# A change to a kernel

A Trainium2 kernel in Tile. Each change is traced through the code before it is run; then its result is given, and at the end why.

## The inputs

From the reference program:

~~~python
D_MODEL = 1024
BATCH = 1
SEQ = 1024
DEPTH = 1
DEC_BATCH = 8
DEC_SEQ = 1
PAST_LEN = 256
PAGE_SIZE = 128
N_HEADS = 8
KV_HEADS = 2
HEADS_PER_GROUP = N_HEADS // KV_HEADS
HEAD_DIM = 64
ROPE_DIM = HEAD_DIM // 4
ROPE_THETA = 500000.0
CMP_BLOCK = 32
CMP_STRIDE = 16
CMP_HIDDEN = 256
SEL_BLOCK = 64
N_SEL = 16
WINDOW = 512
Q_BLOCK = 128
FORCED_SCORE = 1e6
CONV_WIDTH = D_MODEL // 2
CONV_K = 3
ATTN_WIDTH = N_HEADS * HEAD_DIM
KV_WIDTH = KV_HEADS * HEAD_DIM
N_BRANCH = 2
SPLIT_SIZES = (ATTN_WIDTH, 6 * KV_WIDTH, 3 * N_HEADS, ATTN_WIDTH, 3 * CONV_WIDTH, CONV_WIDTH, N_BRANCH * D_MODEL)
IN_WIDTH = sum(SPLIT_SIZES)
RMS_EPS = 1e-6
kernel_name = "nsa_shortconv_gated_hybrid_step"
_drawn_inputs = setup_inputs
def setup_inputs(seed: int = 0) -> dict:
    key = jax.random.key(seed)
    ks = jax.random.split(key, 24)
    n_pages = PAST_LEN // PAGE_SIZE
    n_phys = (5 * DEC_BATCH * n_pages) // 4
    wbuf = min(WINDOW, PAST_LEN)
    f32 = jnp.float32
    def nrm(k, shape, s):
        return jax.random.normal(k, shape, f32) * s
    page_table = jax.random.permutation(ks[0], n_phys)[:DEC_BATCH * n_pages].reshape(DEC_BATCH, n_pages).astype(jnp.int32)
    return {
        "x_prompt": nrm(ks[1], (BATCH, SEQ, D_MODEL), 1.0),
        "x_sample": nrm(ks[2], (DEC_BATCH, DEC_SEQ, D_MODEL), 1.0),
        "cache_kv_pages": nrm(ks[3], (DEPTH, n_phys, PAGE_SIZE, 4, KV_HEADS, HEAD_DIM), 1.0),
        "state_win_kv": nrm(ks[4], (DEPTH, DEC_BATCH, wbuf, 2, KV_HEADS, HEAD_DIM), 1.0),
        "state_conv": nrm(ks[5], (DEPTH, DEC_BATCH, CONV_K - 1, CONV_WIDTH), 1.0),
        "page_table": page_table,
        "c_prompt": nrm(ks[6], (BATCH, D_MODEL), 1.0),
        "c_sample": nrm(ks[7], (DEC_BATCH, D_MODEL), 1.0),
        "w_ada": nrm(ks[8], (DEPTH, D_MODEL, 3 * D_MODEL), 0.5 * D_MODEL ** -0.5),
        "b_ada": nrm(ks[9], (DEPTH, 3 * D_MODEL), 0.01),
        "g_pre": 1.0 + nrm(ks[10], (DEPTH, D_MODEL), 0.02),
        "g_post": 1.0 + nrm(ks[11], (DEPTH, D_MODEL), 0.02),
        "w_in": nrm(ks[12], (DEPTH, D_MODEL, IN_WIDTH), D_MODEL ** -0.5),
        "pe_cmp": nrm(ks[13], (DEPTH, 2, CMP_BLOCK, HEAD_DIM), 0.02),
        "w_cmp1": nrm(ks[14], (DEPTH, 2, CMP_BLOCK * HEAD_DIM, CMP_HIDDEN), (CMP_BLOCK * HEAD_DIM) ** -0.5),
        "w_cmp2": nrm(ks[15], (DEPTH, 2, CMP_HIDDEN, HEAD_DIM), CMP_HIDDEN ** -0.5),
        "conv_w": nrm(ks[16], (DEPTH, CONV_K, CONV_WIDTH), CONV_K ** -0.5),
        "w_br_a": nrm(ks[17], (DEPTH, ATTN_WIDTH, D_MODEL), ATTN_WIDTH ** -0.5),
        "w_br_b": nrm(ks[18], (DEPTH, CONV_WIDTH, D_MODEL), CONV_WIDTH ** -0.5),
        "w_out": nrm(ks[19], (DEPTH, D_MODEL, D_MODEL), D_MODEL ** -0.5),
    }
def setup_inputs(seed=0):
    import zlib
    import numpy as np
    out = dict(_drawn_inputs(seed))
    spreads = {}
    factors = {'b_ada': 2.808, 'g_post': 8.0, 'pe_cmp': 8.0}
    for name, (base, spread) in spreads.items():
        noise = np.random.default_rng([zlib.crc32(name.encode()), seed]).standard_normal(out[name].shape)
        drawn = base * np.exp(spread * noise) if base else spread * noise
        out[name] = __import__('jax').numpy.asarray(drawn.astype(out[name].dtype))
    for name, factor in factors.items():
        out[name] = (out[name] * factor).astype(out[name].dtype)
    return out
~~~

## The kernel

This version passes the check below. Parts that the changes do not touch are left out, as marked.

~~~python
from contextlib import ExitStack
import numpy as np
import concourse.bass as bass
import concourse.tile as tile
from concourse import mybir
from concourse.masks import make_identity
import concourse._compat as _compat
def _quiet(msg, *args, **kwargs):
    pass
_compat.warn_once_per_call_stack = _quiet
bass.log.warn_once_per_call_stack = _quiet
F32 = mybir.dt.float32
# ... lines 13 to 15 left out
OP = mybir.AluOpType
AX = mybir.AxisListType
PSUM = bass.MemoryType.PSUM
D = 1024
T = 1024
NS = 8
TT = T + NS
CH = TT // 3
KT = D // 128
# ... lines 25 to 27 left out
EPS = 1.0e-6
def constants():
# ... lines 30 to 34 left out
    rope = np.stack([np.concatenate([co, co]), np.concatenate([-si, si])]).astype(np.float32)
# ... lines 36 to 59 left out
    return dict(k_rope=rope, k_big=big, k_smp=smsk.astype(np.float32), k_sel=sel)
def build(tc, I, O, stop=None, dbg=None):
# ... lines 62 to 65 left out
def _build(ctx, tc, nc, I, O, stop, dbg):
    def pool(name, side=None, ctx_=ctx, bufs=1):
        return ctx_.enter_context(tc.tile_pool(name=name, bufs=bufs, side=side, reuse_waits="tile"))
    def dma(out, in_):
        return nc.sync.dma_start(out, in_)
    V, A, P, PE = nc.vector, nc.scalar, nc.gpsimd, nc.tensor
# ... lines 72 to 74 left out
    def bank(tag):
        return psum.tile([128, 512], F32, name="ps" + tag, tag=tag, bufs=NB[tag])
    def f32(ap):
        return ap.bitcast(F32)
    def mm(out, lhsT, rhs, start, stop):
        PE.matmul(out, lhsT, rhs, start=start, stop=stop, skip_group_check=True)
    def copy(eng, out, in_):
        if eng is A:
            A.activation(out, in_, AF.Copy)
        else:
            eng.tensor_copy(out, in_)
    def sub(eng, out, a, b):
        eng.tensor_tensor(out=out, in0=a, in1=b, op=OP.subtract)
    ident = cst.tile([128, 128], F32, name="ident")
    make_identity(nc, ident)
    kbig = cst.tile([128, 768 + 120 + 1], F32, name="kbig")
    ksmp = cst.tile([64, 264], F32, name="ksmp")
    ksel = cst.tile([19, 153], F32, name="ksel")
    msk, cmsk, pmod = kbig[:, 0:768], kbig[:, 768:888], kbig[:, 888:889]
    prmT = cst.tile([128, 52], F32, name="prmT")
    cA = cst.tile([128, KT, 18], F32R, name="cA")
    cB = cst.tile([128, KT, 18], F32R, name="cB")
    mhalf = cst.tile([128, 1], F32, name="mhalf")
# ... lines 98 to 112 left out
    Hh = hp.tile([128, KT, TT], F32R, name="Hh")
    Hl = hp.tile([128, KT, TT], F32R, name="Hl")
    w_in = I["w_in"][0].rearrange("(k p) c -> p k c", p=128)
    class Weights:
# ... lines 117 to 121 left out
        def add(self, shape, srcs):
# ... lines 123 to 130 left out
        def load(self):
            if self.nl >= len(self.items) or self.nl >= self.nsp + 3:
                return
            shape, srcs = self.items[self.nl]
            t = wp.tile([128] + list(shape), F32, name="wraw", tag="wraw", bufs=3)
            for dst, src in srcs:
                dma(dst(t), src)
            self.raw[self.nl] = t
            self.nl += 1
        def do_split(self):
            n = self.nsp
            if n >= len(self.items) or n >= self.nr + 3:
                return
            self.load()
            shape, _ = self.items[n]
            r = self.raw.pop(n)
            h = wp.tile([128] + list(shape), F32R, name="wh", tag="wh", bufs=3)
            l = wp.tile([128] + list(shape), F32R, name="wl", tag="wl", bufs=3)
            copy(self.hi, h, r)
            sub(self.lo, l, r, h)
            self.split[n] = (h, l)
            self.nsp += 1
            self.load()
        def get(self):
            while self.nsp <= self.ng:
                self.do_split()
            r = self.split.pop(self.ng)
            self.ng += 1
            return r
        def release(self):
            self.nr += 1
            self.do_split()
    W = Weights()
    w1 = [I["w_cmp1"][0, i].rearrange("(k p) c -> p k c", p=128) for i in range(2)]
    def w1_items(kind):
        for j in range(8):
            W.add((2, 256), [(lambda t: t, w1[kind][:, 2 * j:2 * j + 2, :])])
    kvc = lambda k: [(KV0 + 128 * k, 128)]
    W.add_cols(kvc(0))
    W.add_cols(kvc(1))
    w1_items(0)
    W.add_cols(kvc(2))
    w1_items(1)
    for k in (3, 4, 5):
        W.add_cols(kvc(k))
    for j in range(4):
        W.add_cols([(Q0 + 64 * j, 64), (Q0 + 64 * (j + 4), 64)])
    def proj(evac, M=128):
        ws = [W.get(), W.get()]
        for c in range(3):
            acc = bank("acc")
            cs = slice(c * CH, (c + 1) * CH)
            for k in range(KT):
                wh, wl = ws[k // 4]
                o = acc[:M, :CH]
                mm(o, wh[:, k % 4, :], Hh[:, k, cs], k == 0, False)
                mm(o, wh[:, k % 4, :], Hl[:, k, cs], False, False)
                mm(o, wl[:, k % 4, :], Hh[:, k, cs], False, k == KT - 1)
                if c == 2 and k == 3:
                    W.release()
                if k < KT - 1:
                    yield (c, k)
            if c == 2:
                W.release()
            evac(c, acc[:M, :CH], cs)
            yield (c, KT - 1)
    def run(gen, hooks=None):
# ... lines 198 to 363 stand in the diff
    for j in range(2):
        src = I["page_table"]
        dma(pti[64 * j:64 * j + 64, :], bass.AP(tensor=src.tensor, offset=src.offset + j, ap=[[0, 64], [2, NS]]))
    copy(V, ptf, pti)
    V.tensor_scalar(ptf, ptf, 64.0, pmod, op0=OP.mult, op1=OP.add)
    for i, (mul, add) in enumerate(((4.0, 0.0), (4.0, 1.0), (2.0, 1.0))):
        for par in range(2):
            V.tensor_scalar(pif[:, i, :, par], ptf, 2.0 * mul, par * mul + add, op0=OP.mult, op1=OP.add)
    copy(V, idx, pif)
    cache = I["cache_kv_pages"][0]
    rows1 = cache.rearrange("n p k g d -> (n p k) (g d)")
    rows2 = cache.rearrange("n p (h k) g d -> (n p h) (k g d)", h=2)
    def gather(out, s, what):
        for par in range(2):
            nc.gpsimd.indirect_dma_start(
                out=out[:, par], out_offset=None, in_=rows2 if what == 2 else rows1,
                in_offset=bass.IndirectOffsetOnAxis(ap=idx[:, what, s, par:par + 1], axis=0))
# ... lines 381 to 401 stand in the diff
        pt = bank("T")
        for t in range(4):
            PE.transpose(pt[:, t * 128:(t + 1) * 128], raw[:, (t0 + t) * 128:(t0 + t + 1) * 128], ident)
        kvt = rp.tile([128, 4, 128], F32, name="kvt", tag="kvt", bufs=2)
        p4 = pt.rearrange("p (t c) -> p t c", t=4)
        if kind < 4 or hf == 1:
            copy(A, kvt, p4)
            if kind < 4:
                dst = O["kv_rows_prompt"][0, 0, t0 * 128:(t0 + 4) * 128, kind].rearrange(
                    "(t p) g d -> p t (g d)", p=128)
            else:
                dst = O["win_kv_prompt"][0, 0, :, kind - 4].rearrange("(t p) g d -> p t (g d)", p=128)
            dma(dst, kvt)
        if kind in (3, 5):
            v = VS[(kind - 3) // 2]
            pg = pt.rearrange("p (t g d) -> p t g d", t=4, g=2)
            hi = v[:, t0:t0 + 4, :, 0:64]
            copy(A, hi, pg)
            sub(V, v[:, t0:t0 + 4, :, 64:128], pg, hi)
    def sample_rows(kind):
        raw = raws[kind]
        pt = bank("T")
        PE.transpose(pt[:NS, 0:128], raw[:, T:TT], ident)
        copy(V, kvs[:, kind, :], pt[:NS, 0:128])
        if kind in (2, 4):
            copy(V, kn[:, kind // 2 - 1, :], raw[:, T:TT])
    def make_keys(kind):
        b = kind // 2 - 1
        raw = raws[kind]
        for g in range(2):
            r, o = slice(64 * g, 64 * g + 64), slice(64 - 64 * g, 128 - 64 * g)
            copy(A, KS[b][g][r, :], raw[r, 0:T])
            sub(V, KS[b][g][o, :], raw[r, 0:T], KS[b][g][r, :])
    NC = 386
    X = [xp.tile([128, 387, 8], F32R, name=f"X{i}") for i in range(2)]
    for t in X:
        V.memset(f32(t[:, 386]), 0.0)
    xf = xp.tile([128, 64, 8], F32, name="xf")
    w2r = xp.tile([128, 2, 2, 64], F32, name="w2r")
    w2h = xp.tile([128, 2, 2, 64], F32R, name="w2h")
    w2l = xp.tile([128, 2, 2, 64], F32R, name="w2l")
    hidp = {}
    G = {}
    def gathers(kind, s0, s1):
        for s in range(s0, s1):
            if s % 2 == 0:
                G[kind, s // 2] = xp.tile([128, 2, 2, 128], F32, name="G", tag="G", bufs=4)
            gather(G[kind, s // 2][:, s % 2], s, kind)
# ... lines 450 to 452 left out
    def x_sample(kind, s0):
        pt = bank("S")
        g2 = xp.tile([128, 2, 2, 128], F32, name="G2", tag="G2", bufs=1)
        for g in range(2):
            copy(A, g2[:, :, g, :].rearrange("p s (a d) -> p s a d", a=2),
                 G[kind, s0 // 2][:, :, :, 64 * g:64 * g + 64])
        for i in range(4):
            PE.transpose(pt[:, i * 128:(i + 1) * 128], g2[:, i // 2, i % 2, :], ident)
        split_x(slice(128 + 32 * s0, 128 + 32 * s0 + 64), pt.rearrange("p (c m) -> p c m", m=8))
    def x_prompt(kind, g):
        raw = raws[kind]
# ... lines 464 to 469 left out
    def compress1(kind):
        hidp[kind] = [bank("S"), bank("S")]
        for j in range(8):
            wh, wl = W.get()
            for jj in range(2):
                kt = 2 * j + jj
                c0, m = kt // 8, kt % 8
# ... lines 477 to 485 left out
    def compress_act(kind):
# ... lines 487 to 493 left out
        for hh in range(2):
# ... lines 495 to 501 left out
            V.tensor_scalar(y, ps[:, 0:NC], b[:, 0:1], 0.5, op0=OP.add, op1=OP.mult)
            V.scalar_tensor_tensor(y, t, 1.0, y, op0=OP.add, op1=OP.mult)
            copy(A, sh[:, hh, :], y)
            sub(V, sl[:, hh, :], y, sh[:, hh, :])
        sil[kind] = (sh, sl)
    def compress2(kind):
        sh, sl = sil[kind]
        ps = bank("T")
        for hh in range(2):
            wh, wl = (w[:, hh].rearrange("p a d -> p (a d)") for w in (w2h, w2l))
            mm(ps[:, 0:384], wh, sh[:, hh, 0:384], hh == 0, False)
            mm(ps[:, 0:384], wh, sl[:, hh, 0:384], False, False)
            mm(ps[:, 0:384], wl, sh[:, hh, 0:384], False, hh == 1)
        if kind == 0:
            for g in range(2):
                r, o = slice(64 * g, 64 * g + 64), slice(64 - 64 * g, 128 - 64 * g)
                src = ps[r, 64 * g:64 * g + 64]
                copy(V, kc[r, g, :], src)
                sub(V, kc[o, g, :], src, kc[r, g, :])
            copy(V, kcs, ps[:, 128:384])
        else:
            v = xp.tile([64, 2, 2, 64], F32, name="cv", tag="cv", bufs=1)
            for i in range(2):
                copy(V, v[:, :, i, :], ps[0:64, 0:128].rearrange("p (g c) -> p g c", g=2))
            vsm = xp.tile([128, 256], F32, name="cvs", tag="cvs", bufs=1)
            copy(A, vsm, ps[:, 128:384])
            pt = bank("T")
            for g in range(2):
                PE.transpose(pt[:, g * 64:g * 64 + 64], v[:, g].rearrange("p i c -> p (i c)"), ident[:64, :64])
            for i in range(2):
                PE.transpose(pt[:, 128 + i * 128:256 + i * 128], vsm[:, i * 128:(i + 1) * 128], ident)
            V.memset(f32(vc), 0.0)
            for g in range(2):
                src = pt[:, g * 64:g * 64 + 64]
                copy(V, vc[:, g, 0:64], src)
                sub(V, vc[0:64, g, 64:128], src[0:64], vc[0:64, g, 0:64])
            copy(V, vcs, pt[:, 128:384].rearrange("p (i c) -> p i c", i=2))
    def q_evac(j):
        def evac(c, acc, cs):
            A.activation(QO[:, j, cs], acc, AF.Copy, scale=-0.125)
            rope(QO[:, j, cs], c, cs)
# ... lines 543 to 556 stand in the diff
        x_prompt(1, 0)
        x_prompt(1, 1)
        x_pe(1)
    run(proj(kv_evac(2)), {(0, 1): lambda: h2(), (0, 2): lambda: compress2(0),
                           (0, 4): lambda: x_sample(1, 0), (1, 0): lambda: x_sample(1, 2),
                           (1, 4): lambda: x_sample(1, 4), (2, 0): lambda: x_sample(1, 6),
                           (2, 2): lambda: rows_out(1, 0), (2, 4): lambda: rows_out(1, 1),
                           (2, 6): lambda: sample_rows(1)})
    compress1(1)
    compress_act(1)
    make_keys(2)
    gen = proj(kv_evac(3))
# ... lines 569 to 575 stand in the diff
    def h4():
# ... lines 577 to 583 stand in the diff
    dma(gr, w_in[:, :, G0:G0 + 24])
    V.memset(f32(g56), 0.0)
    V.memset(f32(g24), 0.0)
    copy(V, g56[:, :, 0:24], gr)
    copy(V, g24[:, :, 0:24], gr)
    sub(V, g56[:, :, 32:56], gr, g56[:, :, 0:24])
    run(proj(q_evac(0)), {(0, 2): lambda: rows_out(5, 0), (0, 6): lambda: rows_out(5, 1),
                          (1, 0): lambda: sample_rows(5)})
    gz = gp.tile([56, TT], F32, name="gz")
    for c in range(3):
        acc = bank("acc")
        cs = slice(c * CH, (c + 1) * CH)
        for k in range(KT):
            mm(acc[:56, :CH], g56[:, k, :], Hh[:, k, cs], k == 0, False)
            mm(acc[:56, :CH], g24[:, k, :], Hl[:, k, cs], False, k == KT - 1)
        copy(A, gz[:, cs], acc[:56, :CH])
    def gates():
        pt = bank("T")
        for t in range(8):
            PE.transpose(pt[:, t * 56:(t + 1) * 56], gz[:, t * 128:(t + 1) * 128], ident[:56, :56])
        gt = gp.tile([128, 8, 56], F32, name="gt", tag="gt", bufs=1)
        copy(V, gt, pt[:, 0:448].rearrange("p (t c) -> p t c", t=8))
        V.tensor_tensor(out=gate, in0=gt[:, :, 0:24], in1=gt[:, :, 32:56], op=OP.add)
        A.activation(gate, gate, AF.Tanh, scale=0.5)
        V.tensor_scalar(gate, gate, 0.5, 0.5, op0=OP.mult, op1=OP.add)
        pt = bank("T")
        PE.transpose(pt[:NS, 0:56], gz[:, T:TT], ident[:56, :56])
        copy(V, gt[:NS, 0, :], pt[:NS, 0:56])
        V.tensor_tensor(out=gsm, in0=gt[:NS, 0, 0:24], in1=gt[:NS, 0, 32:56], op=OP.add)
        A.activation(gsm, gsm, AF.Tanh, scale=0.5)
        V.tensor_scalar(gsm, gsm, 0.5, 0.5, op0=OP.mult, op1=OP.add)
        for s in range(NS):
            dma(gsr[8 * s:8 * s + 8, :], gsm[s:s + 1, :].rearrange("o (h b) -> o h b", b=3))
        dma(O["kv_rows_sample"][0, :, 0].rearrange("s k g d -> s (k g d)"), kvs[:, 0:4, :].rearrange("s k c -> s (k c)"))
        dma(O["win_kv_sample"][0, :, 256].rearrange("s k g d -> s (k g d)"),
            kvs[:, 4:6, :].rearrange("s k c -> s (k c)"))
# ... lines 620 to 626 stand in the diff
    if stop == "q":
        att.close()
        return
    wba = I["w_br_a"][0].rearrange("(h j p) c -> h p j c", h=2, p=64)
    wbb = I["w_br_b"][0].rearrange("(k p) c -> p k c", p=128)
    wada = I["w_ada"][0].rearrange("(k p) c -> p k c", p=128)
    CONV = (CC0, CX0, CB0, CG0)
    for f in range(4):
        for c0 in CONV:
            W.add_cols([(c0 + 128 * f, 128)])
    for f in range(KT):
        W.add_cols([(GB0 + 128 * f, 128)])
        W.add((4, 128), [(lambda t: t, wbb[:, :, 128 * f:128 * f + 128])])
    for b in range(2):
        for k in range(KT):
            W.add((1, 512), [(lambda t: t, wada[:, k:k + 1, 2048 + 512 * b:2560 + 512 * b])])
    for j in range(4):
        W.add_cols([(ZA0 + 64 * j, 64), (ZA0 + 64 * (j + 4), 64)])
    for f in range(KT):
        W.add_cols([(GA0 + 128 * f, 128)])
# ... lines 647 to 655 stand in the diff
        u = sp.tile([128, TT + 2], F32, name="u", tag="u", bufs=1)
        wt = [prmT[:, 8 + 4 * j + f:9 + 4 * j + f] for j in range(3)]
        def e_cc(c, acc, cs):
            if c == 0:
                V.memset(u[:, 0:2], 0.0)
            copy(A, u[:, 2 + cs.start:2 + cs.stop], acc)
        def e_cx(c, acc, cs):
            us = u[:, 2 + cs.start:2 + cs.stop]
            V.tensor_tensor(out=us, in0=acc, in1=us, op=OP.mult)
            n = CH if c < 2 else CH - NS
            o = y[:, cs.start:cs.start + n]
            V.tensor_scalar(o, u[:, cs.start:cs.start + n], wt[0], None, op0=OP.mult)
            for j in (1, 2):
                V.scalar_tensor_tensor(o, u[:, cs.start + j:cs.start + j + n], wt[j], o, op0=OP.mult, op1=OP.add)
            if c == 2:
                o = y[:, T:TT]
                st = scT[:, f].rearrange("p (s j) -> p s j", j=2)
                V.tensor_scalar(o, st[:, :, 0], wt[0], None, op0=OP.mult)
                V.scalar_tensor_tensor(o, st[:, :, 1], wt[1], o, op0=OP.mult, op1=OP.add)
                V.scalar_tensor_tensor(o, u[:, T + 2:TT + 2], wt[2], o, op0=OP.mult, op1=OP.add)
                pt = bank("T")
                PE.transpose(pt[:10, 0:128], u[:, T:TT + 2], ident)
# ... lines 678 to 680 left out
        def e_cg(c, acc, cs):
            t = sp.tile([128, 512], F32, name="ct", tag="tmp", bufs=1)[:, 0:CH]
            A.activation(t, acc, AF.Tanh, scale=0.5)
            V.scalar_tensor_tensor(t, t, 1.0, acc, op0=OP.add, op1=OP.mult)
            V.scalar_tensor_tensor(y[:, cs], t, 0.5, y[:, cs], op0=OP.mult, op1=OP.mult)
        for e in (e_cc, e_cx, e_cb, e_cg):
            yield from proj(e)
# ... lines 688 to 707 left out
    WMAX = {0: 64, 1: 1024, 2: 640}
# ... lines 709 to 730 left out
    def a_steps(u):
        hh, lo = None, None
        u.P = ap.tile([128, 4, WMAX[u.br]], F32, name=f"P{u.br}", tag=f"P{u.br}", bufs=1)
        u.mx = ap.tile([128, 4, 2], F32, name="mx", tag="mx", bufs=3)
        u.sm = ap.tile([128, 8], F32, name="sm", tag="sm", bufs=3)
        if u.br == 0:
            K = kc[:, u.g, :]
        else:
            K = KS[u.br - 1][u.g]
        k0 = u.blocks[0] * 128
        r = slice(64 * u.g, 64 * u.g + 64)
        for j in range(4):
            hh, lo = QT[u.i]
            for ci, (o, n, m) in enumerate(u.ch):
# ... lines 745 to 750 left out
                if ci == len(u.ch) - 1:
                    A.activation(u.P[:, j, 0:u.n], u.P[:, j, 0:u.n], AF.Exp, bias=u.mx[:, j, ci:ci + 1], scale=-1.0,
                                 accum_out=u.sm[:, j:j + 1])
# ... lines 754 to 768 left out
    def b_steps(u):
# ... lines 770 to 787 left out
        for n, kb in enumerate(u.blocks):
# ... lines 789 to 800 left out
        if u.br == 2:
            o = OB.pop(key)
            r = slice(64 * u.g, 64 * u.g + 64)
            tmp = ap.tile([128, 512], F32, name="ot", tag="tmp", bufs=1)[0:64].rearrange("p (j q) -> p j q", j=4)
# ... lines 805 to 822 left out
    for n in range(len(units) + LAG):
# ... lines 824 to 842 left out
                next(lb)
                ib += 1
            advance(share)
        for _ in lb:
            pass
        for _ in la:
            pass
    for _ in filler:
        pass
    actx.close()
    att.close()
    if dbg is not None and "o" in dbg:
        dma(O["dq"], QO)
        for f in range(3):
            dma(O["dy"][f], YB[f])
# ... lines 858 to 871 stand in the diff
        if n % 24 == 8 and n // 24 < 3:
            f = n // 24
            copy(A, YH[:, f, :], YB[f])
            sub(V, YL[:, f, :], YB[f], YH[:, f, :])
# ... lines 876 to 886 stand in the diff
        V.memset(qd, 0.0)
        V.memset(qa, 0.0)
        for g in range(2):
            r = slice(64 * g, 64 * g + 64)
            src = QO[r, :, T:TT].rearrange("p j s -> p s j")
            copy(V, qa[r].rearrange("p (s h) -> p s h", h=8)[:, :, 4 * g:4 * g + 4], src)
            for s in range(NS):
                copy(V, qd[r, s, 8 * s + 4 * g:8 * s + 4 * g + 4], QO[r, :, T + s])
        yield
        os_ = bank("O")[:, 0:64]
        def softmax(ps, n, mask, gcol):
            p = sp.tile([64, 264], F32, name="sP", tag="sP", bufs=2)
            st = sp.tile([64, 4], F32, name="st", tag="st", bufs=2)
            if mask is not None:
                V.tensor_tensor_reduce(out=p[:, :n], in0=ps, in1=mask, scale=1.0, scalar=0.1 * BIG,
                                       op0=OP.add, op1=OP.min, accum_out=st[:, 0:1])
                src = p[:, :n]
            else:
                V.tensor_reduce(out=st[:, 0:1], in_=ps, axis=AX.X, op=OP.min)
                src = ps
            A.activation(p[:, :n], src, AF.Exp, bias=st[:, 0:1], scale=-1.0, accum_out=st[:, 1:2])
# ... lines 908 to 911 left out
        def transposed(p):
            pt = bank("T")
            for i in range(2):
                PE.transpose(pt[:, 64 * i:64 * i + 64], p[:, 128 * i:128 * i + 128], ident[:64, :64])
            t = sp.tile([128, 2, 64], F32, name="sPT", tag="sPT", bufs=2)
            copy(V, t, pt[:, 0:128].rearrange("p (i r) -> p i r", i=2))
            return t
        ps = bank("S")[:64, 0:256]
        mm(ps, qa, kcs, True, True)
        p = softmax(ps, 256, ksmp[:, 0:256], 0)
# ... lines 922 to 924 left out
        for i in range(2):
            mm(os_, vcs[:, i, :], pT[:, i, :], i == 0, False)
        yield
        for b in range(2):
# ... lines 929 to 959 left out
            mm(os_, kvs[:, 3 + 2 * b, :], pn, False, False)
            for s in range(NS):
                for i in range(2):
                    mm(os_[:, 8 * s:8 * s + 8], vals[s][:, i, 128:256], pT[:, i, 8 * s:8 * s + 8], False,
# ... lines 964 to 966 left out
        for g in range(2):
            r = slice(64 * g, 64 * g + 64)
            copy(V, QO[r, :, T:TT].rearrange("p j s -> p s j"),
                 os_[r].rearrange("p (s h) -> p s h", h=8)[:, :, 4 * g:4 * g + 4])
    def branch_mm(acc, w, Xh, Xl, cs):
        wh, wl = w
        for k in range(4):
            mm(acc, wh[:, k, :], Xh[:, k, cs], k == 0, False)
            mm(acc, wh[:, k, :], Xl[:, k, cs], False, False)
            mm(acc, wl[:, k, :], Xh[:, k, cs], False, k == 3)
    steps = sample_steps()
    for f in range(KT):
        def e_gb(c, acc, cs):
            A.activation(M[:, f, cs], acc, AF.Tanh, scale=0.5)
        for c, k in proj(e_gb):
            if k in (3, 7):
                next(steps, None)
        w = W.get()
        for c in range(3):
            acc = bank("acc")[:, :CH]
            cs = slice(c * CH, (c + 1) * CH)
            branch_mm(acc, w, YH, YL, cs)
            V.scalar_tensor_tensor(M[:, f, cs], M[:, f, cs], 1.0, acc, op0=OP.add, op1=OP.mult)
        W.release()
    for _ in steps:
        pass
    sctx.close()
    bctx.close()
    ggp = pool("ggp", "left")
    GG = ggp.tile([128, D], F32, name="GG")
    GS = ggp.tile([NS, D], F32, name="GS")
    ogctx = ExitStack()
    op_ = pool("og", "left", ogctx)
# ... lines 1000 to 1006 stand in the diff
    gps = tp.tile([128, D], F32, name="gps")
    src = I["g_post"]
    dma(gps, bass.AP(tensor=src.tensor, offset=src.offset, ap=[[0, 128], [1, D]]))
    for b in range(2):
        acc = bank("acc")
        for k in range(KT):
            wh, wl = W.get()
            mm(acc[:18, :], cA[:, k, :], wh[:, 0, :], k == 0, False)
            mm(acc[:18, :], cB[:, k, :], wl[:, 0, :], False, k == KT - 1)
            W.release()
        copy(A, gm[0:18, 512 * b:512 * b + 512], acc[:18, :])
    for b in range(2):
        cs = slice(512 * b, 512 * b + 512)
        ps = bank("S")
        mm(ps, ksel[:, 9:137], gm[:, cs], True, True)
        V.tensor_tensor(out=GG[:, cs], in0=ps, in1=gps[:, cs], op=OP.mult)
        ps = bank("S")
        mm(ps[:NS, :], ksel[:, 137:145], gm[:, cs], True, True)
        V.tensor_tensor(out=GS[:, cs], in0=ps[:NS, :], in1=gps[:NS, cs], op=OP.mult)
    for j in range(4):
        def e_za(c, acc, cs):
            t = tp.tile([128, CH], F32, name="zt", tag="zt", bufs=2)
            A.activation(t, acc, AF.Tanh, scale=0.5)
            V.scalar_tensor_tensor(t, t, 1.0, acc, op0=OP.add, op1=OP.mult)
            V.scalar_tensor_tensor(t, t, 0.5, QO[:, j, cs], op0=OP.mult, op1=OP.mult)
            copy(A, OAh[:, j, cs], t)
            sub(V, OAl[:, j, cs], t, OAh[:, j, cs])
        for _ in proj(e_za):
            pass
    tctx.close()
    qctx.close()
    sgp = pool("sgp", "left", ogctx)
    sg = sgp.tile([128, KT, TT], F32, name="sg")
    for f in range(KT):
        def e_ga(c, acc, cs):
            A.activation(sg[:, f, cs], acc, AF.Tanh, scale=0.5)
        for _ in proj(e_ga):
            pass
    hctx.close()
    wo = pool("wo", "right")
# ... lines 1047 to 1066 left out
    def finish(ps, n, x, g, dst):
        sq = ob.tile([128, 512], F32, name="sq", tag="sq", bufs=1)
# ... lines 1069 to 1072 left out
        V.tensor_tensor(out=st[:n, 2:3], in0=st[:n, 0:1], in1=st[:n, 1:2], op=OP.add)
        V.tensor_scalar(st[:n, 2:3], st[:n, 2:3], 1.0 / D, EPS, op0=OP.mult, op1=OP.add)
        P.tensor_tensor(out=st[:n, 3:4], in0=st[:n, 2:3], in1=mhalf[:n], op=OP.pow)
# ... lines 1076 to 1086 left out
    xsm = ob.tile([NS, D], F32, name="xsm")
    dma(xsm, I["x_sample"][:, 0, :])
    ps = [bank("S"), bank("S")]
    for h in range(2):
        cs = slice(512 * h, 512 * h + 512)
# ... lines 1092 to 1098 left out
        ps = [bank("T"), bank("T")]
# ... lines 1100 to 1103 left out
    def split_m(t):
        ts = slice(128 * t, 128 * t + 128)
# ... lines 1106 to 1118 left out
        ps = [bank(tag), bank(tag)]
# ... lines 1120 to 1131 left out
_OUTS = {'y_prompt': (1, 1024, 1024), 'y_sample': (8, 1, 1024), 'kv_rows_prompt': (1, 1, 1024, 4, 2, 64),
# ... lines 1133 to 1135 left out
def kernel(**inputs):
# ... lines 1137 to 1141 left out
    I = {n: nc.dram_tensor(n, a.shape, mybir.dt.from_np(a.dtype), kind="ExternalInput").ap()
         for n, a in arrays.items()}
    O = {n: nc.dram_tensor(n, s, F32, kind="ExternalOutput").ap() for n, s in _OUTS.items()}
# ... lines 1145 to 1148 left out
~~~

## The check

Each version is built for the chip and then run in the instruction-level simulator with its race detector on. The run must end, and the outputs must be finite and agree with the reference within bounds. A version can fail by a data race, a semaphore race, a deadlock, NaN or inf, wrong values, a read of memory that it has not written, or a refusal by the build. The simulator fills memory that was never written with NaN and refuses most reads of bytes that still belong to an earlier tile. Tile gives a tile its slot at its first write; tiles of one tag take their slots in the order in which the code first writes them, while other ready work may be reordered; a deadlock over slots is found when the kernel is built.

## Change 1, to the kernel above

~~~diff
--- before.py
+++ after.py
@@ -198,166 +198,196 @@
         for ck in gen:
             if hooks and ck in hooks:
                 hooks[ck]()
-    with ExitStack() as sctx:
-        sp = pool("start", "right", sctx)
-        prm = sp.tile([52, 128], F32, name="prm")
-        ct = sp.tile([9, D], F32, name="ct")
-        sct = sp.tile([16, 512], F32, name="sct")
-        wa = I["w_ada"][0].rearrange("(k p) c -> p k c", p=128)
-        wraw, xs, ss = {}, {}, {}
-        def load_ada(b):
-            for q in range(4):
-                t = sp.tile([128, 2, 512], F32, name="ar", tag="ar", bufs=6)
-                dma(t, wa[:, 2 * q:2 * q + 2, b * 512:(b + 1) * 512])
-                wraw[b, q] = t
-        def load_x(t):
-            if t < 8:
-                x = sp.tile([128, D], F32, name="x", tag="x", bufs=6)
-                dma(x, I["x_prompt"][0, t * 128:(t + 1) * 128, :])
-            else:
-                x = sp.tile([NS, D], F32, name="xsm")
-                dma(x, I["x_sample"][:, 0, :])
-            xs[t] = x
-        dma(ct[0:1, :], I["c_prompt"])
-        dma(ct[1:9, :], I["c_sample"])
-        load_ada(2)
-        load_x(0)
-        dma(ksel, I["k_sel"])
-        mod = sp.tile([19, 2 * D], F32, name="mod")
-        dma(mod[18:19, :], I["b_ada"][:, 0:2 * D])
-        dma(prm[0:8, :], I["g_pre"][0].rearrange("(a b) -> a b", b=128))
-        dma(prm[8:20, :], I["conv_w"][0].rearrange("j (a b) -> (j a) b", b=128))
-        dma(prm[20:52, :], I["pe_cmp"][0].rearrange("k (a c) b -> (k a) (c b)", c=2))
-        th = sp.tile([9, D], F32, name="th")
-        A.activation(th, ct, AF.Tanh, scale=0.5)
-        V.scalar_tensor_tensor(th, th, 1.0, ct, op0=OP.add, op1=OP.mult)
+    rctx = ExitStack()
+    rp = pool("p1", "left", rctx)
+    sctx = ExitStack()
+    sp = pool("start", "right", sctx)
+    prm = sp.tile([52, 128], F32, name="prm")
+    ct = sp.tile([9, D], F32, name="ct")
+    sct = sp.tile([16, 512], F32, name="sct")
+    wa = I["w_ada"][0].rearrange("(k p) c -> p k c", p=128)
+    wraw, xs, ss = {}, {}, {}
+    def load_ada(b):
+        for q in range(4):
+            t = sp.tile([128, 2, 512], F32, name="ar", tag="ar", bufs=5)
+            dma(t, wa[:, 2 * q:2 * q + 2, b * 512:(b + 1) * 512])
+            wraw[b, q] = t
+    def load_x(t):
+        if t < 8:
+            x = sp.tile([128, D], F32, name="x", tag="x", bufs=5)
+            dma(x, I["x_prompt"][0, t * 128:(t + 1) * 128, :])
+        else:
+            x = sp.tile([NS, D], F32, name="xsm")
+            dma(x, I["x_sample"][:, 0, :])
+        xs[t] = x
+    dma(ct[0:1, :], I["c_prompt"])
+    dma(ct[1:9, :], I["c_sample"])
+    load_ada(2)
+    load_x(0)
+    dma(ksel, I["k_sel"])
+    mod = sp.tile([19, 2 * D], F32, name="mod")
+    dma(mod[18:19, :], I["b_ada"][:, 0:2 * D])
+    dma(prm[0:8, :], I["g_pre"][0].rearrange("(a b) -> a b", b=128))
+    dma(prm[8:20, :], I["conv_w"][0].rearrange("j (a b) -> (j a) b", b=128))
+    dma(prm[20:52, :], I["pe_cmp"][0].rearrange("k (a c) b -> (k a) (c b)", c=2))
+    th = sp.tile([9, D], F32, name="th")
+    A.activation(th, ct, AF.Tanh, scale=0.5)
+    V.scalar_tensor_tensor(th, th, 1.0, ct, op0=OP.add, op1=OP.mult)
+    pt = bank("T")
+    for k in range(KT):
+        PE.transpose(pt[:, k * 9:(k + 1) * 9], th[:, k * 128:(k + 1) * 128], ident[:9, :9])
+    cf = sp.tile([128, KT, 9], F32, name="cf")
+    V.tensor_scalar(cf, pt[:, 0:72].rearrange("p (k c) -> p k c", c=9), 0.5, None, op0=OP.mult)
+    V.memset(f32(cB), 0.0)
+    copy(V, cA[:, :, 0:9], cf)
+    sub(V, cA[:, :, 9:18], cf, cA[:, :, 0:9])
+    copy(V, cB[:, :, 0:9], cf)
+    def norm_x(t):
+        n = 128 if t < 8 else NS
+        x = xs[t]
+        sq = sp.tile([128, D], F32, name="sq", tag="sq", bufs=1)
+        ss = sp.tile([128, 2], F32, name="ss", tag="ss", bufs=3)
+        A.activation(sq[:n], x, AF.Square, accum_out=ss[:n, 0:1])
+        V.tensor_scalar(ss[:n, 1:2], ss[:n, 0:1], 1.0 / D, EPS, op0=OP.mult, op1=OP.add)
+        P.tensor_tensor(out=ss[:n, 0:1], in0=ss[:n, 1:2], in1=mhalf[:n], op=OP.pow)
+        V.tensor_scalar(x, x, ss[:n, 0:1], None, op0=OP.mult)
+    xT = sp.tile([128, KT, 384], F32, name="xT")
+    mods = {}
+    def ada(b):
+        ps = bank("acc")
+        for q in range(4):
+            r = wraw.pop((b, q))
+            for j in range(2):
+                k = 2 * q + j
+                h = sp.tile([128, 512], F32R, name="ah", tag="ah", bufs=4)
+                l = sp.tile([128, 512], F32R, name="al", tag="al", bufs=4)
+                copy(A, h, r[:, j, :])
+                sub(P if k % 4 == 1 and b != 1 else V, l, r[:, j, :], h)
+                mm(ps[:18, :], cA[:, k, :], h, k == 0, False)
+                mm(ps[:18, :], cB[:, k, :], l, False, k == KT - 1)
+        m = mod[:, b * 512:(b + 1) * 512]
+        copy(V, m[0:18, :], ps[:18, :])
         pt = bank("T")
-        for k in range(KT):
-            PE.transpose(pt[:, k * 9:(k + 1) * 9], th[:, k * 128:(k + 1) * 128], ident[:9, :9])
-        cf = sp.tile([128, KT, 9], F32, name="cf")
-        V.tensor_scalar(cf, pt[:, 0:72].rearrange("p (k c) -> p k c", c=9), 0.5, None, op0=OP.mult)
-        V.memset(f32(cB), 0.0)
-        copy(V, cA[:, :, 0:9], cf)
-        sub(V, cA[:, :, 9:18], cf, cA[:, :, 0:9])
-        copy(V, cB[:, :, 0:9], cf)
-        def norm_x(t):
+        for f in range(4):
+            mm(pt[:, f * 9:(f + 1) * 9], m[:, f * 128:(f + 1) * 128], ksel[:, 0:9], True, True)
+        return pt[:, 0:36].rearrange("p (f c) -> p f c", c=9)
+    mA = sp.tile([128, KT, 9], F32, name="mA")
+    mB = sp.tile([128, KT, 9], F32, name="mB")
+    def scale_done(b, ps):
+        f0 = 4 * (b - 2)
+        for f in range(4):
+            V.tensor_scalar(mA[:, f0 + f, :], ps[:, f, :], 1.0, prmT[:, f0 + f:f0 + f + 1],
+                            op0=OP.add, op1=OP.mult)
+    def trans_x(ts, f):
+        pt = bank("S")
+        o = 0
+        for t in ts:
             n = 128 if t < 8 else NS
-            x = xs[t]
-            sq = sp.tile([128, D], F32, name="sq", tag="sq", bufs=1)
-            ss = sp.tile([128, 2], F32, name="ss", tag="ss", bufs=3)
-            A.activation(sq[:n], x, AF.Square, accum_out=ss[:n, 0:1])
-            V.tensor_scalar(ss[:n, 1:2], ss[:n, 0:1], 1.0 / D, EPS, op0=OP.mult, op1=OP.add)
-            P.tensor_tensor(out=ss[:n, 0:1], in0=ss[:n, 1:2], in1=mhalf[:n], op=OP.pow)
-            V.tensor_scalar(x, x, ss[:n, 0:1], None, op0=OP.mult)
-        xT = sp.tile([128, KT, 384], F32, name="xT")
-        mods = {}
-        def ada(b):
-            ps = bank("acc")
-            for q in range(4):
-                r = wraw.pop((b, q))
-                for j in range(2):
-                    k = 2 * q + j
-                    h = sp.tile([128, 512], F32R, name="ah", tag="ah", bufs=4)
-                    l = sp.tile([128, 512], F32R, name="al", tag="al", bufs=4)
-                    copy(A, h, r[:, j, :])
-                    sub(P if k % 4 == 1 and b != 1 else V, l, r[:, j, :], h)
-                    mm(ps[:18, :], cA[:, k, :], h, k == 0, False)
-                    mm(ps[:18, :], cB[:, k, :], l, False, k == KT - 1)
-            m = mod[:, b * 512:(b + 1) * 512]
-            copy(V, m[0:18, :], ps[:18, :])
-            pt = bank("T")
-            for f in range(4):
-                mm(pt[:, f * 9:(f + 1) * 9], m[:, f * 128:(f + 1) * 128], ksel[:, 0:9], True, True)
-            return pt[:, 0:36].rearrange("p (f c) -> p f c", c=9)
-        mA = sp.tile([128, KT, 9], F32, name="mA")
-        mB = sp.tile([128, KT, 9], F32, name="mB")
-        def scale_done(b, ps):
-            f0 = 4 * (b - 2)
-            for f in range(4):
-                V.tensor_scalar(mA[:, f0 + f, :], ps[:, f, :], 1.0, prmT[:, f0 + f:f0 + f + 1],
-                                op0=OP.add, op1=OP.mult)
-        def trans_x(ts, f):
-            pt = bank("S")
-            o = 0
-            for t in ts:
-                n = 128 if t < 8 else NS
-                PE.transpose(pt[:, o:o + n], xs[t][:, f * 128:(f + 1) * 128], ident[:n, :n])
-                o += n
-            return pt
-        def make_h(f, src, c0, n):
-            cs = slice(c0, c0 + n)
-            A.activation(Hh[:, f, cs], src, AF.Identity, bias=mB[:, f, 0:1], scale=mA[:, f, 0:1])
-            tmp = sp.tile([128, 384], F32, name="htmp", tag="htmp", bufs=3)
-            V.tensor_scalar(tmp[:, :n], src, mA[:, f, 0:1], mB[:, f, 0:1], op0=OP.mult, op1=OP.add)
-            sub(P if f % 3 == 2 else V, Hl[:, f, cs], tmp[:, :n], Hh[:, f, cs])
-        load_ada(0)
-        load_x(1)
-        load_ada(3)
-        load_x(2)
-        pt = bank("T")
-        PE.transpose(pt[:, 0:52], prm, ident[:52, :52])
-        copy(V, prmT, pt[:, 0:52])
-        norm_x(0)
-        scale_done(2, ada(2))
-        for i in range(3):
-            W.load()
-        load_ada(1)
-        for t in (3, 4, 5, 6, 7, 8):
-            load_x(t)
-        dma(kbig, I["k_big"])
-        dma(ksmp, I["k_smp"])
-        dma(sct, I["state_conv"][0].rearrange("s j c -> (s j) c"))
-        norm_x(1)
-        copy(V, mB[:, 0:4, :], ada(0))
-        norm_x(2)
-        for f in range(KT):
-            copy(A if f % 2 else V, xT[:, f, :], trans_x((0, 1, 2), f)[:, 0:384])
-        scale_done(3, ada(3))
-        for f in range(4):
-            make_h(f, xT[:, f, :], 0, 384)
-        W.do_split()
-        W.do_split()
-        copy(V, mB[:, 4:8, :], ada(1))
-        for f in range(4, KT):
-            make_h(f, xT[:, f, :], 0, 384)
-        for t in (3, 4, 5):
-            norm_x(t)
-        for f in range(KT):
-            make_h(f, trans_x((3, 4, 5), f)[:, 0:384], 384, 384)
-        for t in (6, 7, 8):
-            norm_x(t)
-        hs = sp.tile([128, KT, NS], F32, name="hs")
-        for f in range(KT):
-            pt = trans_x((6, 7, 8), f)
-            make_h(f, pt[:, 0:256], 768, 256)
-            V.tensor_tensor(out=hs[:, f, :], in0=pt[:, 256:264], in1=mA[:, f, 1:9], op=OP.mult)
-        V.tensor_tensor(out=hs, in0=hs, in1=mB[:, :, 1:9], op=OP.add)
-        copy(V, Hh[:, :, T:TT], hs)
-        sub(V, Hl[:, :, T:TT], hs, Hh[:, :, T:TT])
+            PE.transpose(pt[:, o:o + n], xs[t][:, f * 128:(f + 1) * 128], ident[:n, :n])
+            o += n
+        return pt
+    def make_h(f, src, c0, n):
+        cs = slice(c0, c0 + n)
+        A.activation(Hh[:, f, cs], src, AF.Identity, bias=mB[:, f, 0:1], scale=mA[:, f, 0:1])
+        tmp = sp.tile([128, 384], F32, name="htmp", tag="htmp", bufs=3)
+        V.tensor_scalar(tmp[:, :n], src, mA[:, f, 0:1], mB[:, f, 0:1], op0=OP.mult, op1=OP.add)
+        sub(P if f % 3 == 2 else V, Hl[:, f, cs], tmp[:, :n], Hh[:, f, cs])
+    load_ada(0)
+    load_x(1)
+    load_ada(3)
+    load_x(2)
+    pt = bank("T")
+    PE.transpose(pt[:, 0:52], prm, ident[:52, :52])
+    copy(V, prmT, pt[:, 0:52])
+    norm_x(0)
+    scale_done(2, ada(2))
+    for i in range(3):
+        W.load()
+    load_ada(1)
+    for t in (3, 4, 5, 6, 7, 8):
+        load_x(t)
+    dma(kbig, I["k_big"])
+    dma(ksmp, I["k_smp"])
+    dma(sct, I["state_conv"][0].rearrange("s j c -> (s j) c"))
+    norm_x(1)
+    copy(V, mB[:, 0:4, :], ada(0))
+    norm_x(2)
+    for f in range(KT):
+        copy(A if f % 2 else V, xT[:, f, :], trans_x((0, 1, 2), f)[:, 0:384])
+    scale_done(3, ada(3))
+    for f in range(4):
+        make_h(f, xT[:, f, :], 0, 384)
+    W.do_split()
+    W.do_split()
+    copy(V, mB[:, 4:8, :], ada(1))
+    for f in range(4, KT):
+        make_h(f, xT[:, f, :], 0, 384)
+    for t in (3, 4, 5):
+        norm_x(t)
+    def group1(f):
+        make_h(f, trans_x((3, 4, 5), f)[:, 0:384], 384, 384)
+    hs = sp.tile([128, KT, NS], F32, name="hs")
+    def group2(f):
+        pt = trans_x((6, 7, 8), f)
+        make_h(f, pt[:, 0:256], 768, 256)
+        V.tensor_tensor(out=hs[:, f, :], in0=pt[:, 256:264], in1=mA[:, f, 1:9], op=OP.mult)
+        V.tensor_tensor(out=hs[:, f, :], in0=hs[:, f, :], in1=mB[:, f, 1:9], op=OP.add)
+        copy(V, Hh[:, f, T:TT], hs[:, f, :])
+        sub(V, Hl[:, f, T:TT], hs[:, f, :], Hh[:, f, T:TT])
+    def start_end():
         pt = bank("T")
         for f in range(4):
             PE.transpose(pt[:, f * 16:(f + 1) * 16], sct[:, f * 128:(f + 1) * 128], ident[:16, :16])
         copy(V, scT, pt[:, 0:64].rearrange("p (f c) -> p f c", c=16))
-    if dbg is not None and "h" in dbg:
-        dma(O["dh"], f32(Hh)); dma(O["dl"], f32(Hl))
-    if stop == "h":
-        return
-    att = ExitStack()
-    qctx = ctx.enter_context(ExitStack())
-    qp = pool("qp", "right", qctx)
-    kp = pool("kp", "left", att)
-    QO = qp.tile([128, 4, TT], F32, name="QO")
-    KS = [[kp.tile([128, T], F32R, name=f"K{b}{g}") for g in range(2)] for b in range(2)]
-    p1 = ExitStack()
-    rp = pool("p1", "right", p1)
-    xctx = ExitStack()
-    xp = pool("xp", "left", xctx)
+        sctx.close()
     tabs = rp.tile([128, 2, TT], F32, name="tabs")
     V.memset(tabs[:, 0, :], 1.0)
     V.memset(tabs[:, 1, :], 0.0)
     for i in range(2):
         for h in range(2):
             dma(tabs[64 * h:64 * h + 16, i, :], I["k_rope"][i])
+    SHUF = [(r + 8 if r < 8 else r - 8) if r < 16 else r for r in range(32)]
+    def rope(raw, c, cs):
+        pr = rp.tile([128, CH], F32, name="pr", tag="pr", bufs=2)
+        V.stream_shuffle(pr, raw, SHUF)
+        V.tensor_tensor(out=pr, in0=pr, in1=tabs[:, 1, cs], op=OP.mult)
+        P.tensor_tensor(out=raw, in0=raw, in1=tabs[:, 0, cs], op=OP.mult)
+        V.tensor_tensor(out=raw, in0=raw, in1=pr, op=OP.add)
+    raws = {}
+    def kv_evac(kind):
+        raws[kind] = rp.tile([128, TT], F32, name="kvraw", tag="kvraw", bufs=2)
+        def evac(c, acc, cs):
+            copy(A, raws[kind][:, cs], acc)
+            if kind % 2 == 0:
+                rope(raws[kind][:, cs], c, cs)
+        return evac
+    gen0 = proj(kv_evac(0))
+    for c, k in gen0:
+        if c == 0:
+            group1(k)
+            if k == 5:
+                for t in (6, 7, 8):
+                    norm_x(t)
+        elif c == 1:
+            group2(k)
+            if k == KT - 1:
+                start_end()
+                break
+    if dbg is not None and "h" in dbg:
+        for _ in gen0:
+            pass
+        dma(O["dh"], f32(Hh)); dma(O["dl"], f32(Hl))
+    if stop == "h":
+        rctx.close()
+        return
+    att = ExitStack()
+    qctx = ctx.enter_context(ExitStack())
+    qp = pool("qp", "right", qctx)
+    kp = pool("kp", "right", att)
+    QO = qp.tile([128, 4, TT], F32, name="QO")
+    KS = [[kp.tile([128, T], F32R, name=f"K{b}{g}") for g in range(2)] for b in range(2)]
+    xctx = ExitStack()
+    xp = pool("xp", "left", xctx)
     pti = rp.tile([128, NS], I32, name="pti")
     ptf = rp.tile([128, NS], F32, name="ptf")
     pif = rp.tile([128, 3, NS, 2], F32, name="pif")
@@ -381,21 +411,6 @@
     dma(O["win_kv_sample"][0, :, 0:256].rearrange("s t a g d -> s (t a g d)"),
         I["state_win_kv"][0].rearrange("s t a g d -> s (t a g d)"))
     dma(O["conv_state_sample"][0, :, 0, :], I["state_conv"][0, :, 1, :])
-    SHUF = [(r + 8 if r < 8 else r - 8) if r < 16 else r for r in range(32)]
-    def rope(raw, c, cs):
-        pr = rp.tile([128, CH], F32, name="pr", tag="pr", bufs=2)
-        V.stream_shuffle(pr, raw, SHUF)
-        V.tensor_tensor(out=pr, in0=pr, in1=tabs[:, 1, cs], op=OP.mult)
-        P.tensor_tensor(out=raw, in0=raw, in1=tabs[:, 0, cs], op=OP.mult)
-        V.tensor_tensor(out=raw, in0=raw, in1=pr, op=OP.add)
-    raws = {}
-    def kv_evac(kind):
-        raws[kind] = rp.tile([128, TT], F32, name="kvraw", tag="kvraw", bufs=2)
-        def evac(c, acc, cs):
-            copy(A, raws[kind][:, cs], acc)
-            if kind % 2 == 0:
-                rope(raws[kind][:, cs], c, cs)
-        return evac
     def rows_out(kind, hf):
         raw = raws[kind]
         t0 = 4 * hf
@@ -543,14 +558,15 @@
         return evac
     gathers(0, 0, 8)
     x_pe(0)
-    run(proj(kv_evac(0)), {(1, 0): lambda: x_sample(0, 0), (1, 4): lambda: x_sample(0, 2),
-                           (2, 0): lambda: x_sample(0, 4), (2, 4): lambda: x_sample(0, 6)})
-    gathers(1, 0, 8)
+    run(gen0)
     def h1():
         x_prompt(0, 0)
         x_prompt(0, 1)
-    run(proj(kv_evac(1)), {(0, 2): h1, (1, 0): lambda: rows_out(0, 0), (1, 4): lambda: rows_out(0, 1),
-                           (2, 0): lambda: sample_rows(0)})
+    run(proj(kv_evac(1)), {(0, 3): h1, (0, 4): lambda: rows_out(0, 0), (0, 7): lambda: rows_out(0, 1),
+                           (1, 2): lambda: x_sample(0, 0), (1, 5): lambda: x_sample(0, 2),
+                           (2, 0): lambda: sample_rows(0),
+                           (2, 2): lambda: x_sample(0, 4), (2, 5): lambda: x_sample(0, 6)})
+    gathers(1, 0, 8)
     compress1(0)
     compress_act(0)
     def h2():
@@ -569,7 +585,7 @@
     run(gen, {(0, 2): lambda: rows_out(2, 0), (0, 5): lambda: rows_out(2, 1), (1, 0): lambda: sample_rows(2),
               (1, 4): lambda: compress2(1)})
     xctx.close()
-    vp = pool("vp", "left", att)
+    vp = pool("vp", "right", att)
     VS = [vp.tile([128, 8, 2, 128], F32R, name=f"V{b}") for b in range(2)]
     run(proj(kv_evac(4)), {(0, 2): lambda: rows_out(3, 0), (0, 6): lambda: rows_out(3, 1),
                            (1, 0): lambda: sample_rows(3)})
@@ -577,7 +593,8 @@
         make_keys(4)
     run(proj(kv_evac(5)), {(0, 1): h4, (0, 4): lambda: rows_out(4, 0), (1, 0): lambda: rows_out(4, 1),
                            (1, 4): lambda: sample_rows(4)})
-    gp = pool("gp", "left", p1)
+    gctx = ExitStack()
+    gp = pool("gp", "left", gctx)
     gr = gp.tile([128, KT, 24], F32, name="gr")
     g56 = gp.tile([128, KT, 56], F32R, name="g56")
     g24 = gp.tile([128, KT, 56], F32R, name="g24")
@@ -620,7 +637,8 @@
     run(proj(q_evac(1)), {(1, 0): gates})
     run(proj(q_evac(2)))
     run(proj(q_evac(3)))
-    p1.close()
+    gctx.close()
+    rctx.close()
     if dbg is not None and "q" in dbg:
         dma(O["dq"], QO); dma(O["dkc"], f32(kc)); dma(O["dvc"], f32(vc)); dma(O["dg"], gate)
         dma(O["dkcs"], kcs); dma(O["dvcs"], vcs)
@@ -647,9 +665,9 @@
     for f in range(KT):
         W.add((4, 128), [(lambda t, h=h: t[64 * h:64 * h + 64], wba[h, :, :, 128 * f:128 * f + 128]) for h in range(2)])
     yctx = ExitStack()
-    yp = pool("yp", "right", yctx)
+    yp = pool("yp", "left", yctx)
     actx = ExitStack()
-    ap = pool("ap", "right", actx)
+    ap = pool("ap", "left", actx)
     YB = [yp.tile([128, TT], F32, name=f"YB{f}") for f in range(3)]
     csr = cst.tile([10, 512], F32, name="csr")
     def conv_tiles(f, y, sp):
@@ -858,14 +876,12 @@
     if stop == "o":
         yctx.close()
         return
-    mp = pool("mp", "left")
-    M = mp.tile([128, KT, TT], F32, name="M")
     bctx = ExitStack()
-    bp = pool("bp", "left", bctx)
+    bp = pool("bp", "right", bctx)
     YH = bp.tile([128, 4, TT], F32R, name="YH")
     YL = bp.tile([128, 4, TT], F32R, name="YL")
     zctx = ExitStack()
-    zp = pool("zp", "right", zctx)
+    zp = pool("zp", "left", zctx)
     y3 = zp.tile([128, TT], F32, name="y3")
     conv3 = conv_tiles(3, y3, zp)
     for n, _ in enumerate(conv3):
@@ -876,11 +892,13 @@
     copy(A, YH[:, 3, :], y3)
     sub(V, YL[:, 3, :], y3, YH[:, 3, :])
     zctx.close()
-    yctx.close()
     dma(O["conv_state_prompt"][0, 0], csr[0:2, :])
     dma(O["conv_state_sample"][0, :, 1, :], csr[2:10, :])
+    yctx.close()
+    mp = pool("mp", "left")
+    M = mp.tile([128, KT, TT], F32, name="M")
     sctx = ExitStack()
-    sp = pool("smp", "right", sctx)
+    sp = pool("smp", "left", sctx)
     def sample_steps():
         qd = sp.tile([128, NS, 64], F32, name="qd")
         qa = sp.tile([128, 64], F32, name="qa")
@@ -1000,7 +1018,7 @@
     OAh = op_.tile([128, 4, TT], F32R, name="OAh")
     OAl = op_.tile([128, 4, TT], F32R, name="OAl")
     tctx = ExitStack()
-    tp = pool("tp", "right", tctx)
+    tp = pool("tp", "left", tctx)
     wa = I["w_ada"][0].rearrange("(k p) c -> p k c", p=128)
     gm = tp.tile([19, D], F32, name="gm")
     dma(gm[18:19, :], I["b_ada"][:, 2048:3072])
~~~

### Trace

1. Diff in order.
 - Start block: leaves its `with`; `p1` pool `rp` now opens first, on the left; tags `ar` and `x` drop from 6 to 5 slots; the last two H groups become `group1(f)`, `group2(f)`; `hs` is finished per f; `start_end()` closes `sctx`.
 - `tabs`, `rope`, `kv_evac` move up; `gen0 = proj(kv_evac(0))` runs beside the groups, breaks at (1, 7) and resumes in `run(gen0)`.
 - `kp`, `vp` go right; `gp` gets `gctx`; `yp`, `ap`, `zp`, `smp`, `tp` go left; `bp` goes right; `mp` opens after `yctx.close()`.
 - Hooks for kinds 0 and 1 shift; `gathers(1, 0, 8)` follows the kind 1 projection.

2. Does `gen0` read columns of H before they are written? CH = 344. At c=0 it reads 0:344, and `make_h(f, xT[:, f, :], 0, 384)` has covered all eight f. At c=1 it reads 344:688. `group1(k)` runs at yields (0,0) to (0,7), and (0,7) comes after the evacuation and before the first c=1 matmul, so 384:768 is complete for f=7 too. At c=2 it reads 688:1032; `group2(k)` at (1,0) to (1,7) writes 768:1024 and T:TT. The break at k=7 comes after `group2(7)`. All columns have writers first.

3. Does `break` kill the generator? The name `gen0` still holds it, so it is not closed; the next trip begins at c=2. The closure `ws` keeps its two weight pairs, and `W.release()` is called only at c == 2. Items 0 and 1 were split by the two `W.do_split()` calls, so `W.get()` needs no new load. This closes.

4. Is the token part of `hs` right when done per f? `in1=mB[:, f, 1:9]` is [128, 8] against `hs[:, f, :]` [128, 8]. mB 0:4 and 4:8 are written by `copy(V, mB[:, 4:8, :], ada(1))` and its peer before. `xs[6..8]` are normalised at (0,5), before `group2(0)` at (1,0). Same sums as before.

5. Can five `ar` slots deadlock? Number the tiles: b=2 is 0-3, b=0 is 4-7, b=3 is 8-11, b=1 is 12-15; tile i waits for the readers of i-5.
 - First: tile 5 waits for tile 0, read in `ada(2)`, which needs `ct`, loaded earlier.
 - Middle: tile 9 waits for tile 4, read in `ada(0)`. Before that in code stands `norm_x(1)`, whose x was queued ahead of `load_ada(3)`.
 - Last: tile 15 waits for tile 10, read in `ada(3)`, after the transposes of x 0, 1, 2. x2 was queued ahead of `load_ada(1)`.
 No cycle.

6. Five `x` slots: x5 waits for x0, x6 for x1, x7 for x2, all last read by `trans_x((0, 1, 2), f)`. Those need no DMA queued behind x5. Closed.

7. PSUM: while an `acc` group is open over c=0 or c=1, the groups use `bank("S")`; `start_end`, called at (1, 7), uses `bank("T")`. Separate tags give separate banks, so the S and T start flags do not clear the open group's bits. `ada` has finished with `acc` by then.

8. Now space. `rp` and the start pool are live together, which they were not before. `rp` also takes tiles (`pti`, `kvt`) after `xp` is stacked above it on the left. Start pool, bytes per partition:
 - `prm` 512, `ct` 4096, `sct` 2048: 6656.
 - `ar` 5 x 4096 = 20480: 27136. `x` 20480: 47616. `xsm` 4096: 51712.
 - `mod` 8192: 59904. `th` 4096: 64000. `cf` 288: 64288.
 - `sq` 4096: 68384. `ss` 3 x 8 = 24: 68408.
 - `xT` 8 x 384 x 4 = 12288: 80696. `ah` and `al` 8 x 2048 = 16384: 97080.
 - `mA`, `mB` 576: 97656. `hs` 256: 97912. `htmp` 3 x 1536 = 4608: 102520.

9. The others live in that phase:
 - `Hh`, `Hl`: 2 x 8 x 1032 x 4 = 66048, giving 168568.
 - `wraw`, `wh`, `wl`: 9 x 2048 = 18432, giving 187000.
 - `rp`: `tabs` 8256, `pr` 2 x 1376 = 2752, `kvraw` 2 x 4128 = 8256, together 19264, giving 206264.
 - Printed `cst` tiles: 512 + 3556 + 1056 + 612 + 208 + 576 + 576 + 4 = 7100, giving 213364.
 The Trainium skill's SBUF page puts the usable part near 208 KiB, that is 224 KiB less 16 KiB of descriptor scratch: 212992. The sum is already 372 bytes above it.

10. Is anything missing from that sum? `csr` in `cst` is 2048. `rp` holds `kvt` 2 x 2048 = 4096 and `pti`, `ptf`, `pif`, 256 together. That brings a pool-wide total to 219764, before the unprinted homes of `scT`, `kc`, `vc`, `kcs`, `gate`. Lines 98 to 112 are left out, and so is the line that builds `nc`; a smaller scratch there would move the limit, but no printed line shows one.

11. Does the old version fit by the same count? Start with six slots each is 102520 + 8192 = 110712; plus 66048, 18432 and 7100 gives 202292, plus `csr` 204340. That leaves 8652 for the hidden constants, so the old layout is consistent with the limit. The new one adds 19264 and saves 8192, a growth of 11072 without `kvt`. The growth exceeds even that room.

12. Could lifetimes rescue it? `sctx.close()` stands in `start_end`, after `kvraw`, `pr` and `tabs` have been written by `gen0`'s c=0 evacuation, while `hs`, `mA` and `x` 6 to 8 are still in use. Both pools must hold memory at once.

13. Remaining places. Left order `rp`, `xp` closed, `gp` closed, `rp` closed, `yp`, `ap` closed, `zp` closed, `yp` closed, `mp`, `smp` closed is a proper stack. On the right, `qp`, `kp`, `vp` close through `att` before `bp`. Kind 2's `kvraw` waits for kind 0, whose readers after `gen0` (h1, both `rows_out`, `sample_rows`) all stand in the kind 1 run. `gathers(1)` refills the four `G` slots after the last `x_sample(0, 6)`. All close.

14. Weighing: data order, slots and banks hold. The one fault is the overlap of `p1` with `start`, which passes the SBUF limit on every schedule, and the build would meet it first. Doubt remains over the unprinted scratch size. The forecast is a refusal for space.

Verdict before the run: the build refuses it (chance of passing: 27 in 100).

### Result

The version was refused by the build.

~~~text
ValueError: Not enough space for pool "start" with 100.1875 kb per partition, max_allocated=0 in MemoryType.SB. There was 85.375 kb per partition left
  Pool allocated at kernel.py:68
  line 1164, in kernel: build(tc, I, O)
  line 63, in build: with ExitStack() as ctx:
~~~

## Trying a fix

Steps 8 to 14 found this overlap. Pool "start" needs 100.1875 kb, 102592 bytes: step 8's 102520 plus 72 for padding three `ss` slots to 32 bytes. With `p1` reserved, 85.375 kb, 87424 bytes, remain. The repair must save 15168 bytes.

~~~diff
--- before.py
+++ after.py
@@ -231,5 +231,5 @@
     dma(prm[8:20, :], I["conv_w"][0].rearrange("j (a b) -> (j a) b", b=128))
     dma(prm[20:52, :], I["pe_cmp"][0].rearrange("k (a c) b -> (k a) (c b)", c=2))
-    th = sp.tile([9, D], F32, name="th")
+    th = sp.tile([9, D], F32, name="th", tag="sq", bufs=1)
     A.activation(th, ct, AF.Tanh, scale=0.5)
     V.scalar_tensor_tensor(th, th, 1.0, ct, op0=OP.add, op1=OP.mult)
@@ -260,6 +260,6 @@
             for j in range(2):
                 k = 2 * q + j
-                h = sp.tile([128, 512], F32R, name="ah", tag="ah", bufs=4)
-                l = sp.tile([128, 512], F32R, name="al", tag="al", bufs=4)
+                h = sp.tile([128, 512], F32R, name="ah", tag="ah", bufs=2)
+                l = sp.tile([128, 512], F32R, name="al", tag="al", bufs=2)
                 copy(A, h, r[:, j, :])
                 sub(P if k % 4 == 1 and b != 1 else V, l, r[:, j, :], h)
@@ -290,5 +290,5 @@
         cs = slice(c0, c0 + n)
         A.activation(Hh[:, f, cs], src, AF.Identity, bias=mB[:, f, 0:1], scale=mA[:, f, 0:1])
-        tmp = sp.tile([128, 384], F32, name="htmp", tag="htmp", bufs=3)
+        tmp = sp.tile([128, 384], F32, name="htmp", tag="htmp", bufs=1)
         V.tensor_scalar(tmp[:, :n], src, mA[:, f, 0:1], mB[:, f, 0:1], op0=OP.mult, op1=OP.add)
         sub(P if f % 3 == 2 else V, Hl[:, f, cs], tmp[:, :n], Hh[:, f, cs])
~~~

Two `ah` and two `al` slots fewer save 8192 bytes, `th` in the `sq` slot 4096, two `htmp` slots fewer 3072: 15360 in all, leaving 87232 against 87424. Each new slot wait is on earlier code, `th` being last read before `norm_x(0)` writes `sq`, so no cycle appears. The margin is only 192 bytes, and the moved pools, whose neighbours are partly unprinted, could hide a second refusal; passing is still likelier. Chance of passing: 77 in 100.

The patched version passed the check.

The run confirms that 15360 bytes saved is enough, and the feared second refusal did not show; the patched version was not run on a chip. The patch cures the fault for the check and keeps the overlap of `gen0` with `group1` and `group2`. It gives up room to run ahead: two slots each are left for `ah` and `al`, and one for `htmp`. No run tested its three hunks apart.

## Why change 1 failed

Pools that are open together must fit together in each partition, whatever their tiles do at run time. The rule comes from the message, which refuses a pool for want of room. Before the change, the `with` block closed `start` ahead of `p1`, so the two could use the same bytes in turn. The fewer `ar` and `x` slots did not pay for ending that.

On a chip. The build refuses this version, so no program exists and nothing reaches a chip.

The trace in hindsight. The forecast was right. Steps 8 to 12 decided it.

Step 8 is false in "`ss` 3 x 8 = 24". Padded slots take 96, so the pool is 102592, and the sums of steps 9 to 11 inherit the slip. Step 9 leaves out the same padding in its 7100 for the `cst` tiles: `kbig`, `ksel`, `prmT` and `mhalf` round up to multiples of 32 bytes, which gives 7200.

Step 12 is false in saying that `tabs` is written by the c=0 evacuation of `gen0`: the memsets and the `k_rope` loads before `gen0` write it, and `rope` only reads it. Step 13 is false in "`qp`, `kp`, `vp` close through `att`": `qp` closes at `qctx.close()`, and `kp` and `vp` go with `att`.

Step 11 left 8652 bytes for constants in lines left out. The printed `p1` tiles come to 23616, so the growth is 15424 against a shortage of 15168, and the old layout likely had only 256 spare. The result settles the doubt of steps 10 and 14 about an unprinted scratch size: no smaller scratch rescued the build.

To carry over. When a change opens one pool before another closes so that two phases overlap, add up all the pools that are then open, each in full with its slots padded, and set the sum against the room of a partition.
